# A change to a kernel

A Trainium2 kernel in Tile. Each change is traced through the code before it is run; then its result is given, and at the end why.

## The inputs

From the reference program:

~~~python
D_MODEL = 1024
BATCH = 1
SEQ = 1024
DEPTH = 1
HEAD_DIM = 64
N_Q_HEADS = 8
N_KV_HEADS = 2
Q_REP = N_Q_HEADS // N_KV_HEADS
ATTN_WIDTH = N_Q_HEADS * HEAD_DIM
KV_WIDTH = N_KV_HEADS * HEAD_DIM
WINDOW = 128
ATTN_BLOCK = 128
N_GMLP_GROUPS = 8
GMLP_WIDTH = D_MODEL - ATTN_WIDTH
GMLP_GROUP_DIM = GMLP_WIDTH // N_GMLP_GROUPS
CHUNK = 128
MIX_WIDTH = ATTN_WIDTH + GMLP_WIDTH
IN_WIDTH = ATTN_WIDTH + 2 * KV_WIDTH + 2 * GMLP_WIDTH
N_EXPERTS = 32
TOP_K = 4
D_FF = D_MODEL
SWIGLU_LIMIT = 7.0
SWIGLU_ALPHA = 1.702
MOE_BLOCK = 128
LN_EPS = 1e-5
DEEPNORM_ALPHA = (2.0 * DEPTH) ** 0.25
DEEPNORM_BETA = (8.0 * DEPTH) ** -0.25
NEG_INF = -1e30
kernel_name = "hybrid_swa_sink_gmlp_moe_deepnorm"
~~~

The reference program's inputs, by name, type and shape:

~~~text
x: float32 [1, 1024, 1024]
w_in: float32 [1, 1024, 1792]
b_in: float32 [1, 1792]
sinks: float32 [1, 8]
ln_v_g: float32 [1, 512]
ln_v_b: float32 [1, 512]
w_spatial: float32 [1, 8, 128, 128]
b_spatial: float32 [1, 8, 128]
w_out: float32 [1, 1024, 1024]
b_out: float32 [1, 1024]
ln1_g: float32 [1, 1024]
ln1_b: float32 [1, 1024]
w_router: float32 [1, 1024, 32]
b_router: float32 [1, 32]
w_gate: float32 [1, 32, 1024, 1024]
b_gate: float32 [1, 32, 1024]
w_up: float32 [1, 32, 1024, 1024]
b_up: float32 [1, 32, 1024]
w_down: float32 [1, 32, 1024, 1024]
b_down: float32 [1, 32, 1024]
ln2_g: float32 [1, 1024]
ln2_b: float32 [1, 1024]
~~~

## The kernel

This version passes the check below. Parts that the changes do not touch are left out, as marked.

~~~python
import math
from contextlib import ExitStack
import concourse.bass as bass
import concourse.tile as tile
from concourse import mybir
from concourse._compat import with_exitstack
F32 = mybir.dt.float32
F32R = mybir.dt.float32r
F16 = mybir.dt.float16
I32 = mybir.dt.int32
AF = mybir.ActivationFunctionType
OP = mybir.AluOpType
AX = mybir.AxisListType
PSUM = bass.MemoryType.PSUM
DRAM = bass.MemoryType.DRAM
S, D, NB = 1024, 1024, 8
# ... lines 17 to 21 left out
NE = 32
# ... lines 23 to 25 left out
CAP = [256, 244, 216, 204, 192, 186, 180, 172, 164, 160, 154, 150, 148, 144, 140, 136,
# ... lines 27 to 42 left out
CAP = [CAP[r] for r in ORDER]
NFL = NE * 12
def whole(m):
    return (m + 15) // 16 * 16
class Layer:
    def __init__(self, tc, ctx, a):
        self.tc, self.nc, self.a = tc, tc.nc, a
        self.base = ctx.enter_context(tc.tile_pool(name="base", bufs=1))
        self.dram = ctx.enter_context(tc.tile_pool(name="dram", bufs=1, space=DRAM))
    def consts(self):
# ... lines 53 to 78 left out
        nc.gpsimd.tensor_scalar(self.dummy[:, 1:2], self.dummy[:, 0:1], -1.0, None, op0=OP.mult)
# ... lines 80 to 114 left out
    def mixer(self):
# ... lines 116 to 123 left out
        with ExitStack() as right:
            def pool(n):
                return right.enter_context(tc.tile_pool(name=n, bufs=1, side="right"))
            self.pl = pool("pl")
            with ExitStack() as main:
                self.px, self.pwt = (main.enter_context(tc.tile_pool(name=n, bufs=1, side="right")) for n in ("px", "pwt"))
                raw = ExitStack()
                self.prw = raw.enter_context(tc.tile_pool(name="prw", bufs=1, side="right"))
                self.project(raw)
        self.pb = self.left.enter_context(tc.tile_pool(name="pb", bufs=1))
# ... lines 134 to 137 left out
    def project(self, raw):
        tc, nc, a = self.tc, self.nc, self.a
        px, pl, pwt, prw, ps = self.px, self.pl, self.pwt, self.prw, self.ps
# ... lines 141 to 151 left out
        def split_w(n):
            t = RW.pop(n)
# ... lines 154 to 160 left out
            W.setdefault(units[n][0], []).append((wh, wl))
# ... lines 162 to 170 left out
        def t_mm(i):
            h = seq[i][0]
            (wh, wl), = W.pop(i)
            pt = ps.tile([128, 512], F32, name="psp", bufs=2)
# ... lines 175 to 179 left out
        def t_out(i, pt):
# ... lines 181 to 183 left out
            if pc[0] == "q":
                nc.scalar.activation(self.q[:, c, hs], pt, AF.Identity, bias=self.bT[:, c:c + 1])
            elif pc == "k":
                for z in range(2):
                    zs = slice(64 * z, 64 * z + 64)
                    nc.vector.tensor_scalar(self.kbd[zs, z, hs], pt[zs], self.bT[zs, c:c + 1], None, op0=OP.add)
            elif pc == "v":
                vt = pl.tile([128, 4, 128], F32, name="vt", bufs=1)
                nc.scalar.activation(vt.rearrange("p a b -> p (a b)"), pt, AF.Identity, bias=self.bT[:, c:c + 1])
                def back():
                    pv = ps.tile([128, 4, 128], F32, name="pst", bufs=2)
                    for t in range(4):
                        nc.tensor.transpose(pv[:, t], vt[:, t], self.iden)
                    nc.vector.tensor_copy(self.v[:, 4 * h:4 * h + 4], pv)
                slots.setdefault(i + 1, []).append(back)
            else:
                nc.scalar.activation(self.u[:, c - 6, hs], pt, AF.Gelu_apprx_tanh, bias=self.bT[:, c:c + 1])
        def m_block(i, t, w):
            h, pc = seq[i]
            b, n = 4 * h + t, int(pc[1])
            pm = ps.tile([128, 512], F32, name="psp", bufs=2)
            ts = slice(128 * t, 128 * t + 128)
            for k in range(8):
                wh, wl = w[k // 4]
                nc.tensor.matmul(pm[:, :256], xh[h, k][:, ts], wh[:, k % 4], start=(k == 0), stop=False)
                nc.tensor.matmul(pm[:, :256], xl[h, k][:, ts], wh[:, k % 4], start=False, stop=False)
                nc.tensor.matmul(pm[:, :256], xh[h, k][:, ts], wl[:, k % 4], start=False, stop=(k == 7))
            g = self.g[:, b, 256 * n:256 * n + 256]
            nc.vector.tensor_add(g, pm[:, :256], self.bvg[:, 256 * n:256 * n + 256])
# ... lines 213 to 216 left out
        def ln1(b):
# ... lines 218 to 221 left out
            nc.vector.tensor_reduce(st[:, 0], g, axis=AX.X, op=OP.add)
            nc.vector.tensor_scalar(st[:, 1], st[:, 0], 1.0 / 64, None, op0=OP.mult)
            nc.vector.tensor_sub(g, g, bc(st[:, 1]))
            nc.scalar.activation(sq, g, AF.Square)
        def ln2(b):
            g, st, sq = LN[b]
            nc.vector.tensor_reduce(st[:, 2], sq, axis=AX.X, op=OP.add)
            nc.vector.tensor_scalar(st[:, 2], st[:, 2], 1.0 / 64, EPS, op0=OP.mult, op1=OP.add)
            nc.gpsimd.tensor_tensor(st[:, 3], st[:, 2], self.mhalf, op=OP.pow)
        def ln3(b):
            g, st, sq = LN.pop(b)
# ... lines 233 to 236 left out
        slots = {}
        def later(i, f, *x):
            slots.setdefault(i, []).append(lambda: f(*x))
# ... lines 240 to 272 left out
        for i, (h, pc) in enumerate(seq):
# ... lines 274 to 279 left out
            else:
                w = W.pop(i)
# ... lines 282 to 299 left out
            for f in slots.pop(i, []):
# ... lines 301 to 319 left out
    def stages(self):
        nc, a, p, ps = self.nc, self.a, self.pk, self.ps
# ... lines 322 to 331 left out
        def scores_mm(b, c):
            k0 = max(b - 1, 0) * 128
            nk = 256 if b else 128
            pp = PS[b, c] = ps.tile([128, 2, 256], F32, name="psc", bufs=2)
            nc.tensor.matmul(pp[:, :, :nk], self.q[:, c, 128 * b:128 * b + 128], self.kbd[:, :, k0:k0 + nk],
                             start=True, stop=True)
        def scores_max(b, c):
# ... lines 339 to 344 left out
            s, st, pp = P[b], ST[b], PS.pop((b, c))
            for z in range(2):
                i = 2 * c + z
                nc.vector.tensor_tensor_reduce(out=s[:, c, z, :nk], in0=pp[:, z, :nk], in1=m0, scale=0.125,
                                               scalar=self.sink[:, i:i + 1], op0=OP.add, op1=OP.max,
                                               accum_out=st[:, 0, i:i + 1])
        def exps(b):
            nk = 256 if b else 128
            s, st = P[b], ST[b]
            nc.vector.tensor_scalar(st[:, 1], st[:, 0], -1.0, None, op0=OP.mult)
            nc.vector.tensor_add(st[:, 2], self.sink, st[:, 1])
            for i in range(8):
                nc.scalar.activation(s[:, i // 2, i % 2, :nk], s[:, i // 2, i % 2, :nk], AF.Exp, bias=st[:, 1, i:i + 1],
                                     accum_out=st[:, 3, i:i + 1])
            nc.scalar.activation(st[:, 2], st[:, 2], AF.Exp)
        def weigh(b):
            nk = 256 if b else 128
            s, st = P[b], ST.pop(b)
            nc.vector.tensor_add(st[:, 4], st[:, 3], st[:, 2])
            nc.vector.reciprocal(st[:, 4], st[:, 4])
            for i in range(8):
                nc.vector.tensor_scalar(s[:, i // 2, i % 2, :nk], s[:, i // 2, i % 2, :nk], st[:, 4, i:i + 1], None,
                                        op0=OP.mult)
        def turn(b):
            s = P.pop(b)
            for i, kb in blocks(b):
                for z in range(2):
                    pp = ps.tile([128, 4, 128], F32, name="pst", bufs=2)
# ... lines 373 to 375 left out
                    nc.scalar.copy(t, pp)
# ... lines 377 to 380 left out
        def attend_mm(b):
            mh, ml = mixed(b)
            po = PS[b] = ps.tile([128, 4, 128], F32, name="pso", bufs=2)
            n = len(blocks(b))
            for i, kb in blocks(b):
                for z in range(2):
                    nc.tensor.matmul(po[64 * z:64 * z + 64], self.v[:, kb, 64 * z:64 * z + 64], PT.pop((b, i, z)),
                                     start=(i == 0), stop=(i == n - 1))
            nc.scalar.copy(mh[:, 0:4], po)
        def attend_ml(b):
            mh, ml = MX[b]
            nc.vector.tensor_sub(ml[:, 0:4], PS.pop(b), mh[:, 0:4].bitcast(F32))
        def gate(b):
            mh, ml = mixed(b)
            pg = ps.tile([128, 4, 128], F32, name="pso", bufs=2)
# ... lines 396 to 404 left out
        def gate_cp(b):
            mh, ml = mixed(b)
            sg = PS.pop((b, "g"))
            nc.scalar.copy(mh[:, 4:8], sg)
            nc.vector.tensor_sub(ml[:, 4:8], sg, mh[:, 4:8].bitcast(F32))
        for f in (scores_mm, scores_max, exps, gate_cp, weigh, turn, attend_mm, attend_ml, gate):
            setattr(self, f.__name__, f)
    def start_out(self):
        tc, nc, a = self.tc, self.nc, self.a
        pt = self.pt = self.left.enter_context(tc.tile_pool(name="pt", bufs=1))
# ... lines 415 to 424 left out
    def weights(self):
# ... lines 426 to 428 left out
        def wo_split(m):
            w = self.wo[m]
            n, cs = m // 4, slice(128 * (m % 4), 128 * (m % 4) + 128)
            nc.scalar.activation(woh[n][:, :, cs], w, AF.Copy)
            nc.vector.tensor_sub(wol[n][:, :, cs], w, woh[n][:, :, cs].bitcast(F32))
            if m < 3:
                self.wo.append(self.wo_piece(m + 5))
# ... lines 436 to 442 left out
    def blocks(self):
        nc, a = self.nc, self.a
        pb, pt, ps = self.pb, self.pt, self.ps
# ... lines 446 to 448 left out
        l1g = self.row(pb, "ln1_g", D)
        l1b = self.row(pb, "ln1_b", D)
# ... lines 451 to 453 left out
        H, PO, HT, PL, TK, P3, HI = {}, {}, {}, {}, {}, {}, {}
# ... lines 455 to 458 left out
        def out_mm(b, n, ks=(4, 5, 6, 7, 0, 1, 2, 3)):
            mh, ml = MX[b]
            if 4 in ks:
                PO[b, n] = ps.tile([128, 512], F32, name="psp", bufs=2)
# ... lines 463 to 467 left out
        def out_add(b, n):
            x = XB[b]
            cs = slice(512 * n, 512 * n + 512)
            nc.vector.tensor_add(x[:, cs], PO.pop((b, n)), x[:, cs])
            if n == 0:
                HT[b] = pb.tile([128, 2, 6], F32, name="bn", bufs=2), pb.tile([128, 4], F32, name="mv", bufs=2)
            nc.vector.bn_stats(HT[b][0][:, n], x[:, cs])
            if n:
                self.scale1(*HT[b])
# ... lines 477 to 491 stand in the diff
                if b == NB - 2:
                    nc.vector.tensor_mul(x, x, l1g)
                nc.vector.tensor_add(x, x, l1b)
# ... lines 495 to 502 stand in the diff
        def norm3a(b):
            hi = HI[b] = pt.tile([128, 2, D], F16, name="t4k", bufs=3)
            nc.scalar.activation(hi[:, 0], XB[b], AF.Copy, scale=HS)
        def norm3b(b, keep=True):
            h, hi = XB[b], HI.pop(b)
            nc.vector.scalar_tensor_tensor(hi[:, 1], h, HS, hi[:, 0], op0=OP.mult, op1=OP.subtract,
                                           accum_out=self.FH[:, b:b + 1])
            nc.sync.dma_start(self.htab[128 * b:128 * b + 128], hi.rearrange("p a d -> p (a d)"))
            if keep:
                keep_h(b)
        def keep_h(b):
            h = XB[b]
            rows = slice(128 * b, 128 * b + 128)
            nc.sync.dma_start(self.h32[rows], h)
            ha = pt.tile([128, D], F32, name="t4k", bufs=3)
            if b < NB - 2:
                nc.gpsimd.tensor_scalar(ha, h, ALPHA, None, op0=OP.mult)
            else:
                nc.scalar.mul(ha, h, ALPHA)
            nc.sync.dma_start(self.acc[rows], ha)
        def route1(b, ns=(0, 1)):
# ... lines 524 to 527 left out
            for n in ns:
                pp = ps.tile([128, 4, 128], F32, name="psc", bufs=2)
# ... lines 530 to 532 left out
                nc.scalar.copy(hT[:, 4 * n:4 * n + 4], pp)
        def route2(b):
            hT = H.pop(b)
            pp = PL[b] = ps.tile([128, 512], F32, name="pst", bufs=2)
# ... lines 537 to 547 left out
        def route3a(b):
            p2 = ps.tile([128, 512], F32, name="psc", bufs=2)
            nc.tensor.matmul(p2[:, :32], PL.pop(b), self.i4, start=True, stop=True)
# ... lines 551 to 555 left out
            nc.gpsimd.tensor_scalar(gt[:, 32:33], t8[:, 0:1], -1.0, None, op0=OP.mult)
            TK[b] = gt, t8, lg
        def route3b(b):
            gt, t8, lg = TK[b]
            nc.scalar.activation(gt[:, 0:32], lg, AF.Exp, bias=gt[:, 32:33])
            nc.scalar.activation(gt[:, 36:40], t8[:, 0:4], AF.Exp, bias=gt[:, 32:33], accum_out=gt[:, 33:34])
# ... lines 562 to 571 left out
        def route4a(b):
            mk = self.M[:, b]
            p3 = P3[b] = ps.tile([128, 512], F32, name="pst", bufs=2)
# ... lines 575 to 579 left out
        def route4p(b):
# ... lines 581 to 583 left out
            nc.vector.scalar_tensor_tensor(sk[:, 0:32], P3.pop(b)[:, :32], 1.0, self.M[:, b], op0=OP.add, op1=OP.mult)
        def route4g(b):
# ... lines 586 to 588 left out
            nc.vector.scalar_tensor_tensor(gt[:, 0:32], gt[:, 0:32], gt[:, 34:35], self.M[:, b], op0=OP.mult, op1=OP.mult)
            nc.vector.tensor_copy(sk[:, 32:64], gt[:, 0:32])
            nc.vector.tensor_sub(gt[:, 0:32], gt[:, 0:32], sk[:, 32:64])
            nc.vector.tensor_scalar(sk[:, 64:96], gt[:, 0:32], G2S, None, op0=OP.mult)
        def early_p(b):
            sk = TK[b][1]
            nc.vector.tensor_tensor(self.prod[:, 0], sk[:, None, 0:32].to_broadcast([128, 2, NE]), self.SR, op=OP.mult)
            nc.vector.tensor_reduce(self.PE[:, b], self.prod[:, 0], axis=AX.X, op=OP.max)
        def route5(b):
            p4 = ps.tile([128, 1024], F16, name="pst", bufs=2)
            nc.tensor.transpose(p4[:96, :128], TK.pop(b), self.iden16)
# ... lines 600 to 606 left out
        for b in range(NB - 1):
# ... lines 608 to 612 left out
            do(norm1, b - 1)
# ... lines 614 to 667 left out
        norm1(b - 1)
# ... lines 669 to 676 left out
        self.places(0, b - 2)
        out_mm(b, 1, (0, 1, 2, 3))
        route1(b - 1)
        self.out.close()
        self.open_more()
        self.loads()
# ... lines 683 to 694 stand in the diff
        norm3a(b)
# ... lines 696 to 709 stand in the diff
        self.places(b - 1, b)
        self.hi(0, 1)
        route4p(b)
        early_p(b)
        self.places(b, b + 1)
        self.rows()
        self.lo(0, 0)
# ... lines 717 to 723 stand in the diff
        for i in (b - 2, b - 1, b):
            route5(i)
        self.loads()
    def open_raw(self):
        p = self.praw = self.held.enter_context(self.tc.tile_pool(name="praw", bufs=1, side="right"))
# ... lines 729 to 739 left out
        self.FL = p.tile([128, NFL], F32, name="FL")
# ... lines 741 to 744 left out
        pv = self.ps.tile([128, 512], F32, name="pst", bufs=2)
        for j in range(2):
            nc.tensor.matmul(pv[:, NE * j:NE * j + NE], self.sel[:32, 0, j:j + 1].to_broadcast([32, 128]), self.iden16[:32, :NE],
                             start=True, stop=True)
        nc.vector.tensor_copy(self.SR, pv[:, :2 * NE].rearrange("p (a e) -> p a e", e=NE))
        self.loads()
    def open_more(self):
# ... lines 752 to 754 left out
        self.XT = [p.tile([128, 2 * D], F16, name=f"xg{i}") for i in range(2)]
        self.nxg = 0
    def choose1(self, b):
        nc = self.nc
        pr = self.pr = self.ps.tile([128, 512], F32, name="pso", bufs=2)
        nc.tensor.matmul(pr[:96, :NE], self.ones16[:, :96], self.cum[:, b], start=True, stop=True)
        for g in range(3):
            nc.tensor.matmul(pr[32 * g:32 * g + 32, 64:65], self.cum[:, b], self.ones16[:, 0:1], start=True, stop=True,
                             tile_position=(0, 32 * g))
    def choose2(self):
        nc, p, pr = self.nc, self.pk, self.pr
# ... lines 766 to 768 left out
        nc.vector.tensor_copy(row, pr[:96, :NE])
        nc.vector.tensor_copy(w[:, 0:1], pr[:96, 64:65])
        nc.vector.scalar_tensor_tensor(eq, row, w[:, 0:1], self.tri, op0=OP.is_equal, op1=OP.mult)
        nc.vector.scalar_tensor_tensor(eq, row, w[:, 0:1], eq, op0=OP.is_gt, op1=OP.add, accum_out=w[:, 1:2])
# ... lines 773 to 778 left out
    def chosen(self):
        nc, p, ps = self.nc, self.base, self.ps
        w, sel = self.chw, self.sel
        pe = ps.tile([128, 512], F32, name="pso", bufs=2)
# ... lines 783 to 785 left out
        nc.vector.scalar_tensor_tensor(w[:32, 2:3], sel[:32, 0, 1:2], -1.0, sel[:32, 0, 0:1], op0=OP.mult, op1=OP.add)
        self.bump = p.tile([32, 3, NE], F16, name="bump")
        for g in range(3):
            nc.vector.tensor_scalar(self.bump[:, g], self.iden[:32, :NE], w[:32, 2:3], 2048.0, op0=OP.mult, op1=OP.mult)
    def ahead(self, b0, b1):
        nc, n = self.nc, b1 - b0
        pv = self.ps.tile([128, 4, 128], F32, name="pso", bufs=2)
        for i in range(n):
            nc.tensor.matmul(pv[:, i // 4, 8 * (i % 4):8 * (i % 4) + 6], self.TS[:, b0 + i],
                             self.sel.rearrange("p a e -> p (a e)"), start=True, stop=True)
        for i in range(0, n, 4):
            m = min(4, n - i)
            v = pv[:, i // 4, :8 * m].rearrange("p (b q) -> p b q", q=8)
# ... lines 799 to 808 left out
    def rows(self):
        nc = self.nc
        ways = []
        for j, o in ((0, 0), (0, 128), (1, 0)):
            ways.append((j, o, min(whole(CAP[j]) - o, 128), self.ps.tile([128, 512], F32, name="pso" if j == 0 else "psc", bufs=2)))
# ... lines 814 to 817 left out
                    nc.tensor.matmul(pt[:m, 0:2], self.iden16[:, :m], self.dum16, start=True, stop=False)
                nc.tensor.matmul(pt[:m, 0:2], self.OHE[:, b, c:c + m], self.V[:, b, 0], start=False, stop=(b == NB - 1))
        for j, o, m, pt in ways:
            t = self.praw.tile([128, 4], F32, name="ixf", bufs=4)
            ix = self.IDX[j, o] = self.praw.tile([128, 1], I32, name="ix", bufs=16)
            nc.vector.tensor_copy(t[:m, 0:2], pt[:m, 0:2])
# ... lines 824 to 830 stand in the diff
            for b in range(NB):
                self.nc.tensor.matmul(pt[:m, 4 * i:4 * i + 4].rearrange("p (a c) -> p a c", c=2), self.OHE[:, b, c:c + m],
                                      self.cols(b, j), start=(b == 0), stop=(b == NB - 1))
        for i, (j, o, m) in enumerate(ways):
            self.weight(j, o, m, pt[:, 4 * i:4 * i + 4])
    def weight(self, j, o, m, src):
        nc, p = self.nc, self.praw
        t = p.tile([128, 4], F32, name="ixf", bufs=4)
        nc.scalar.copy(t[:m, 2:3], src[:m, 2:3])
        gw = self.GW[j, o] = p.tile([128, 1], F32, name="gw", bufs=16)
        nc.scalar.activation(gw[:m], src[:m, 3:4], AF.Identity, scale=1.0 / G2S, bias=t[:m, 2:3])
    def index(self, j, o, m, src):
# ... lines 843 to 845 left out
        nc.scalar.activation(t[:m, 0:1], src[:m, 0:1], AF.Identity, bias=self.dummy[:m, 0:1])
        nc.scalar.activation(ix[:m], src[:m, 1:2], AF.Identity, scale=self.dummy[:m, 1:2], bias=t[:m, 0:1])
    def gather(self, j, o, m, x=None):
        if x is None:
            x = self.XT[self.nxg % 4]
# ... lines 851 to 854 left out
    def hi(self, i, z):
        if z == 0:
            self.W[i] = self.WT[self.nth[i] % 3]
        self.nc.scalar.activation(self.W[i][:, 0, 4 * z:4 * z + 4], self.RAW[i, z], AF.Copy, scale=WS)
    def lo(self, i, z):
        t = self.W[i][:, :, 4 * z:4 * z + 4]
        self.nc.vector.scalar_tensor_tensor(t[:, 1], self.RAW.pop((i, z)), WS, t[:, 0], op0=OP.mult, op1=OP.subtract,
                                            accum_out=self.FL[:, self.nfl:self.nfl + 1])
        self.nfl += 1
    def plan(self):
# ... lines 865 to 871 stand in the diff
                if t % 2:
                    seq += prev[t // 2:t // 2 + 1]
        s, e = NE - 2, NE - 1
        seq += [("g", s, 0), ("d", s - 2, 0), ("u", s, 0), ("d", s - 2, 1), ("g", s, 1), ("d", s - 1, 0), ("u", s, 1),
                ("d", s - 1, 1), ("g", e, 0), ("d", s, 0), ("d", s, 1), ("u", e, 0), ("g", e, 1), ("u", e, 1), None,
                ("d", e, 0), ("d", e, 1)]
        for pc in seq:
            if pc:
                at[pc] = len(pieces)
            pieces.append(pc or (None, 0, 0))
# ... lines 882 to 888 left out
    def loads(self, most=NFL):
        nc, a, E, BI = self.nc, self.a, self.E, self.BI
        end = len(self.halves)
        while self.summed and end <= self.nld < min(self.nfl + len(self.RW), end + NB // 2):
            v = self.nld - end
            w = self.RW[RING[(self.nld - 4) % 7]].rearrange("p (t a) c -> p t (a c)", t=2)
            nc.sync.dma_start(w, self.acc[256 * v:256 * v + 256].rearrange("(t p) c -> p t c", t=2))
            self.X += [w[:, t] for t in range(2)]
            self.nld += 1
        while self.nld < min(self.nfl + len(self.RW), end, most):
            i, z = self.halves[self.nld]
            kind, j, hf = self.pieces[i]
            if j not in E:
                src = self.early[0:1, j:j + 1] if j < 2 else self.slot_e[0:1, j:j + 1]
                E[j] = nc.sync.value_load(src, min_val=0, max_val=NE - 1)
                BI[j] = self.praw.tile([128, 24], F32, name="bi", bufs=6)
                nc.sync.dma_start(BI[j], a["b_e"][bass.ds(E[j], 1)].rearrange("o p c -> p (o c)"))
            w = self.RAW[i, z] = self.RW[self.nld if self.nld < 4 else RING[(self.nld - 4) % 7]]
            nc.sync.dma_start(w, a["w_" + kind][bass.ds(E[j], 1), hf, :, 4 * z:4 * z + 4].rearrange("o p k c -> p (o k) c"))
            self.nld += 1
    def rank(self):
        nc, p, ps = self.nc, self.pm, self.psm
        self.PP = p.tile([128, NB, NE], F16, name="PP")
        w = p.tile([96, 8], F32, name="rkw")
        row = p.tile([128, NE], F32, name="crow")
# ... lines 914 to 920 stand in the diff
        nc.tensor.matmul(pr[:96, 64:65], self.bump.rearrange("p a e -> p (a e)"), self.ones16[:32, 0:1], start=False, stop=True)
        nc.tensor.matmul(pr[:32, 65:66], tot[:, 0], self.ones16[:, 0:1], start=True, stop=True)
        nc.vector.tensor_copy(row, pr[:, :NE])
        nc.vector.tensor_copy(w[:, 0:1], pr[:96, 64:65])
        eq = p.tile([96, NE], F32, name="eq")
        nc.vector.scalar_tensor_tensor(eq, row[:96], w[:, 0:1], self.tri, op0=OP.is_equal, op1=OP.mult)
        nc.vector.scalar_tensor_tensor(eq, row[:96], w[:, 0:1], eq, op0=OP.is_gt, op1=OP.add,
                                       accum_out=w[:, 1:2])
        perm = p.tile([96, 96], F16, name="perm")
        nc.vector.tensor_scalar(perm, self.ibd, w[:, 1:2], None, op0=OP.is_equal)
# ... lines 931 to 937 stand in the diff
        nc.vector.tensor_copy(self.slot_e, pe[0:1, 0:32])
        self.slot_c = p.tile([1, NE], F32, name="slot_c")
        nc.vector.tensor_copy(self.slot_c, pe[0:1, 32:64])
# ... lines 941 to 947 stand in the diff
            for i in range(2):
                nc.scalar.copy(self.V[:, 4 * g:4 * g + 4, 1:, i], pv[:, :, 32 + 32 * i:64 + 32 * i])
    def moe(self):
        tc, nc, a, pm, ps, pmm = self.tc, self.nc, self.a, self.pw, self.psm, self.pm
        IDX, GW, XG, W = self.IDX, self.GW, self.XG, self.W
        XT, HID, YT = {}, {}, {}
        self.XT += [pm.tile([128, 2 * D], F16, name=f"xg{i}") for i in range(2, 4)]
# ... lines 955 to 960 left out
        def onehot(j):
            n = wide(j)
            oh = OH[j] = pm.tile([128, NB, n], F16, name="oh", bufs=1)
            nc.vector.tensor_tensor(oh, self.iota1[:, None, :n].to_broadcast([128, NB, n]),
                                    self.PP[:, :, j:j + 1].to_broadcast([128, NB, n]), op=OP.is_equal)
        def rows_of(j):
            oh = OH.pop(j)
            pt = ps.tile([128, 512], F32, name="pt", bufs=2)
            for i, (o, m) in enumerate(subs(j)):
                m = whole(m)
                p4 = PT[j, o] = pt[:, 4 * i:4 * i + 4]
                for b in range(NB):
                    nc.tensor.matmul(p4[:m].rearrange("p (a c) -> p a c", c=2), oh[:, b, o:o + m], self.cols(b, j), start=(b == 0), stop=(b == NB - 1))
        def index(j):
            for o, m in subs(j):
                src, m = PT.pop((j, o)), whole(m)
# ... lines 977 to 981 left out
        XP = {}
        def xpose(j, o, m):
            if o == 0:
                XT[j] = pm.tile([128, 2, 8, CAP[j]], F16, name=f"xt{j % 2}", bufs=1)
            x = XG.pop((j, o))
            for z in range(2):
                pt = XP[j, o, z] = ps.tile([128, 8, 128], F16, name="pt", bufs=2)
                for k in range(8):
                    nc.tensor.transpose(pt[:, k, :m], x[:m, z * D + 128 * k:z * D + 128 * k + 128],
# ... lines 991 to 997 stand in the diff
            n = 3 * ks[0]
            for k in range(*ks):
                for wz, xz in ((0, 0), (0, 1), (1, 0)):
                    nc.tensor.matmul(out, w[:, wz, k, 128 * fc:128 * fc + 128], x[:, xz, k], start=(n == 0), stop=(n == 23))
                    n += 1
        def bc(t, c0, nf, n):
            return t[:, c0:c0 + nf, None].to_broadcast([128, nf, n])
        def groups(j):
            nf = 4 if CAP[j] <= 128 and j < NE - 1 else 2
            return [(f, nf) for f in range(0, 4, nf)]
        def multiply(i):
            kind, j, hf = pieces[i]
            n = CAP[j]
            w = W.pop(i)
            x = (HID if kind == "d" else XT)[j]
            for f, nf in groups(j):
                pt = ps.tile([128, 512], F32, name="p" + kind, bufs=2)
                pt = PG[kind, j, hf, f] = pt[:, :nf * n].rearrange("p (f n) -> p f n", n=n)
                if (kind, j, hf) != ("d", NE - 1, 0):
                    for q in range(nf):
                        mm(pt[:, q], w, x, f + q)
            if (kind, j, hf) == ("d", NE - 1, 0):
                for q in range(2):
                    for ks in ((0, 4), (4, 8)):
                        for f, nf in groups(j):
                            mm(PG[kind, j, hf, f][:, q], w, x, f + q, ks)
        GV, UV = {}, {}
        def evac(k, out, src, bi, c, nf, n):
            if k == "g":
                for q in range(nf):
                    nc.scalar.activation(out[:, q], src[:, q], AF.Identity, scale=1.0 / (HS * WS), bias=bi[:, c + q:c + q + 1])
            else:
                nc.vector.scalar_tensor_tensor(out, src, 1.0 / (HS * WS), bc(bi, c, nf, n), op0=OP.mult, op1=OP.add)
        def tmp(nm, n, nf):
            return pm.tile([128, 512], F32, name=nm, bufs=2)[:, :nf * n].rearrange("p (f n) -> p f n", n=n)
        def gate1(j, hf, f, nf):
            n, c = CAP[j], 4 * hf + f
            gv = GV[j, c] = tmp("gv", n, nf)
            evac("g", gv, PG.pop(("g", j, hf, f)), BI[j], c, nf, n)
            nc.vector.tensor_scalar(gv, gv, LIMIT, None, op0=OP.min)
        def gate2(j, c):
            nc.scalar.activation(GV[j, c], GV[j, c], AF.Gelu_apprx_sigmoid)
        def glu1(j, hf, f, nf):
            n, c = CAP[j], 4 * hf + f
            if c == 0:
                HID[j] = pm.tile([128, 2, 8, n], F16, name=f"hid{j % 2}", bufs=2)
            uv = UV[j, c] = tmp("uv", n, nf)
            evac("u", uv, PG.pop(("u", j, hf, f)), BI[j], 8 + c, nf, n)
            nc.vector.tensor_scalar(uv, uv, LIMIT, -LIMIT, op0=OP.min, op1=OP.max)
        def glu3(j, c):
            nc.vector.scalar_tensor_tensor(UV[j, c], UV[j, c], 1.0, GV[j, c], op0=OP.add, op1=OP.mult)
        def glu4(j, c, nf):
            nc.scalar.activation(HID[j][:, 0, c:c + nf], UV[j, c], AF.Copy, scale=ZS)
        def glu5(j, c, nf):
            h = HID[j][:, :, c:c + nf]
            nc.vector.scalar_tensor_tensor(h[:, 1], UV[j, c], ZS, h[:, 0], op0=OP.mult, op1=OP.subtract)
        def down(j, hf, f, nf):
            n = CAP[j]
            c = 4 * hf + f
            if c == 0:
                YT[j] = pm.tile([128, 8, wide(j)], F32, name="yt", bufs=1)
                if wide(j) > n:
                    nc.gpsimd.memset(YT[j][:, :, n:], 0.0)
            nc.vector.scalar_tensor_tensor(YT[j][:, c:c + nf, :n], PG.pop(("d", j, hf, f)), 1.0 / (ZS * WS),
                                           bc(BI[j], 16 + c, nf, n), op0=OP.mult, op1=OP.add)
        YP = {}
        def turn(j, o, m):
            m = whole(m)
            for g in range(2):
                pt = YP[j, o, g] = ps.tile([128, 4, 128], F32, name="pt", bufs=2)
                for i in range(4):
                    nc.tensor.transpose(pt[:m, i], YT[j][:, 4 * g + i, o:o + m], self.iden)
        def combine(j, o, m):
            m = whole(m)
            y = pm.tile([128, D], F32, name="y", bufs=2)
            for g in range(2):
                nc.scalar.activation(y[:m, 512 * g:512 * g + 512], YP.pop((j, o, g))[:m].rearrange("p a b -> p (a b)"),
                                     AF.Copy, scale=GW[j, o][:m])
            nc.gpsimd.indirect_dma_start(out=self.acc, out_offset=bass.IndirectOffsetOnAxis(ap=IDX[j, o][:m], axis=0),
                                         in_=y[:m], in_offset=None, compute_op=OP.add)
        TL = NE - 1
        def last1(j):
            m = whole(CAP[j])
            y = self.yl = pm.tile([128, D], F32, name="y", bufs=2)
            for g in range(2):
                cs = slice(512 * g, 512 * g + 512)
                nc.scalar.activation(y[:m, cs], YP.pop((j, 0, g))[:m].rearrange("p a b -> p (a b)"),
                                     AF.Copy, scale=GW[j, 0][:m])
                nc.vector.tensor_add(self.xl[:m, cs], self.xl[:m, cs], y[:m, cs])
        def last2(j):
            m = whole(CAP[j])
            self.sums(self.xl[:m], self.fmv[:m, :, NB], self.junk[:m])
            nc.gpsimd.indirect_dma_start(out=self.acc, out_offset=bass.IndirectOffsetOnAxis(ap=IDX[j, 0][:m], axis=0),
                                         in_=self.yl[:m], in_offset=None, compute_op=OP.add)
        def last3(j):
            m = whole(CAP[j])
            x, mv = self.xl, self.fmv[:, :, NB]
            for g in range(2):
                cs = slice(512 * g, 512 * g + 512)
                nc.vector.scalar_tensor_tensor(x[:m, cs], x[:m, cs], mv[:m, 0:1], self.l2g[:m, cs], op0=OP.add, op1=OP.mult)
                nc.vector.scalar_tensor_tensor(x[:m, cs], x[:m, cs], mv[:m, 2:3], self.l2b[:m, cs], op0=OP.mult, op1=OP.add)
            nc.gpsimd.indirect_dma_start(out=a["out"], out_offset=bass.IndirectOffsetOnAxis(ap=IDX[j, 0][:m], axis=0),
                                         in_=x[:m], in_offset=None)
        n = len(pieces)
        ev = {}
        for j in range(NE):
# ... lines 1104 to 1110 stand in the diff
                    ev.setdefault((max(t - 3 + q, q - 2 if j == 0 else 1), f.__name__), []).append((f, (j, o, m)))
                if j == TL:
                    ev.setdefault((at["d", j, 1] + 2, "turn"), []).append((turn, (j, o, m)))
                    continue
                for f in (turn, combine):
                    ev.setdefault((at["d", j, 1] + 2 + q, f.__name__), []).append((f, (j, o, m)))
        def run(i, *names):
            for nm in names:
                for f, x in ev.pop((i, nm), []):
                    f(*x)
        rank = self.rank()
        next(rank)
        for i in range(-4, n + 4):
            run(i, "index", "turn", "xpose")
# ... lines 1125 to 1133 stand in the diff
            gr = groups(j)
            sp = [(i + LA, z) for z in range(2)] if 1 < i + LA < n and pieces[i + LA][0] else []
            def each(k, fn, *x):
                if kind == k:
                    for f, nf in gr:
                        fn(*[{"j": j, "hf": hf, "f": f, "nf": nf, "c": 4 * hf + f}[q] for q in x])
            for st in SEQ["last" if (kind, j, hf) == ("u", NE - 1, 1) else kind]:
# ... lines 1141 to 1143 left out
                elif st == "l0" or st == "l1":
                    for x in sp[int(st[1]):int(st[1]) + 1]:
                        lo(*x)
                elif st == "g1":
                    each("g", gate1, "j", "hf", "f", "nf")
                elif st == "g2":
                    each("g", gate2, "j", "c")
                elif st == "u1":
                    each("u", glu1, "j", "hf", "f", "nf")
                elif st == "u3":
                    each("u", glu3, "j", "c")
                elif st == "u4":
                    each("u", glu4, "j", "c", "nf")
                elif st == "u5":
                    each("u", glu5, "j", "c", "nf")
                elif st == "d1":
                    each("d", down, "j", "hf", "f", "nf")
                else:
# ... lines 1162 to 1169 stand in the diff
                self.fmv = pmm.tile([128, 4, NB + 1], F32, name="fmv")
                self.xl, self.junk = (x.bitcast(F32) for x in self.XT[2:])
            if i == n - 5:
                self.summed = True
                m = whole(CAP[TL])
                nc.gpsimd.indirect_dma_start(out=self.xl[:m], out_offset=None, in_=self.acc,
                                             in_offset=bass.IndirectOffsetOnAxis(ap=IDX[TL, 0][:m], axis=0))
            self.loads()
# ... lines 1178 to 1183 left out
        assert not ev
    def sums(self, x, mv, junk):
        nc, m = self.nc, x.shape[0]
        nc.scalar.activation(junk, x, AF.Copy, accum_out=mv[:, 3:4])
        nc.scalar.mul(mv[:, 0:1], mv[:, 3:4], -1.0 / D)
        nc.scalar.activation(junk, x, AF.Square, bias=mv[:, 0:1], accum_out=mv[:, 1:2])
        nc.gpsimd.tensor_scalar(mv[:, 1:2], mv[:, 1:2], 1.0 / D, EPS, op0=OP.mult, op1=OP.add)
        nc.gpsimd.tensor_tensor(mv[:, 2:3], mv[:, 1:2], self.mhalf[:m, 0:1], op=OP.pow)
    def first_norm(self, f, b):
        nc, a = self.nc, self.a
        x, mv = self.X[b], self.fmv[:, :, b]
        if f == "s":
            self.sums(x, mv, self.junk)
        else:
            nc.vector.scalar_tensor_tensor(x, x, mv[:, 0:1], self.l2g, op0=OP.add, op1=OP.mult)
            nc.vector.scalar_tensor_tensor(x, x, mv[:, 2:3], self.l2b, op0=OP.mult, op1=OP.add)
            nc.sync.dma_start(a["out"][128 * b:128 * b + 128], x)
    def flags(self, pm):
        nc = self.nc
        bad = pm.tile([128, NFL + NB], F32, name="bad")
        nc.vector.tensor_scalar(bad[:, :NFL], self.FL, 0.0, 0.0, op0=OP.mult, op1=OP.not_equal)
        nc.vector.tensor_scalar(bad[:, NFL:], self.FH, 0.0, 0.0, op0=OP.mult, op1=OP.not_equal)
        bs = pm.tile([128, 1], F16, name="bads")
        nc.vector.tensor_reduce(bs, bad, axis=AX.X, op=OP.max)
        pt = self.psm.tile([128, 512], F32, name="pt", bufs=2)
        nc.tensor.matmul(pt[:, 0:1], self.ones16, bs, start=True, stop=True)
        self.ok = pm.tile([128, 1], F32, name="okf")
        nc.vector.tensor_scalar(self.ok, pt[:, 0:1], 0.5, None, op0=OP.is_lt)
        self.flag = pm.tile([1, 4], I32, name="flag")
        most = pm.tile([1, 1], F32, name="most")
        nc.vector.tensor_scalar(self.over[:, NE:], self.ok[0:1], -1.0, 1.0, op0=OP.mult, op1=OP.add)
# ... lines 1215 to 1217 left out
    def rescue(self):
        tc, nc, a, pm = self.tc, self.nc, self.a, self.pm
        flag, ok = self.flag, self.ok
        some = nc.values_load(flag[0:1, 0:1], min_val=0, max_val=S)
        with tc.If(some > 0):
            with tc.tile_pool(name="rq", bufs=1) as p, tc.tile_pool(name="psq2", bufs=1, space=PSUM) as ps:
# ... lines 1224 to 1227 left out
                nc.vector.tensor_scalar(first, first, ok, None, op0=OP.mult)
# ... lines 1229 to 1243 left out
                with tc.If(allr > 0):
                    for b in range(NB):
                        x = p.tile([128, D], F32, name="x", bufs=2)
                        nc.sync.dma_start(x, self.h32[128 * b:128 * b + 128])
                        nc.vector.tensor_scalar(x, x, ALPHA, None, op0=OP.mult)
                        nc.sync.dma_start(self.acc[128 * b:128 * b + 128], x)
                nk = nc.values_load(which[0:1, 0:1], min_val=0, max_val=NE * NB)
                with tc.For_i(0, nk, 1):
                    nc.vector.tensor_scalar(step, nb, cur[:, 0:1], None, op0=OP.is_le)
                    nc.vector.tensor_reduce(cur[:, 1:2], step, axis=AX.X, op=OP.add)
                    nc.vector.tensor_copy(which[:, 1:2], cur[:, 1:2])
                    nc.vector.tensor_scalar(cur[:, 0:1], cur[:, 0:1], 1.0, None, op0=OP.add)
                    j = nc.values_load(which[0:1, 1:2], min_val=0, max_val=NE - 1)
                    self.block(p, ps, j, first[:, bass.ds(j, 1)])
                self.norm_rows(*(p.tile([128, D], F32, name=n) for n in ("l2g", "l2b")))
                with tc.tile_pool(name="pf", bufs=1) as self.pf:
                    self.final()
    def block(self, p, ps, j, past):
# ... lines 1262 to 1267 left out
        at = p.tile([128, 1], F32, name="at")
# ... lines 1269 to 1273 left out
        nc.vector.tensor_scalar(io, self.iota1[:, :128], at, None, op0=OP.add)
        nc.vector.tensor_scalar(past, at, 128.0, None, op0=OP.add)
        oh = p.tile([128, NB, 128], F16, name="oh")
        for b in range(NB):
            nc.vector.tensor_scalar(oh[:, b], io, pj[:, b:b + 1], None, op0=OP.is_equal)
        pt = ps.tile([128, 512], F32, name="pa", bufs=1)
        for b in range(NB):
            nc.tensor.matmul(pt[:, :4], oh[:, b], vj[:, b], start=(b == 0), stop=(b == NB - 1))
# ... lines 1282 to 1284 left out
        nc.vector.scalar_tensor_tensor(t[:, 0:1], t[:, 1:2], self.dummy[:, 1:2], t[:, 0:1], op0=OP.mult, op1=OP.add)
        nc.vector.tensor_scalar(ix, t[:, 0:1], self.dummy[:, 0:1], None, op0=OP.add)
        gw = p.tile([128, 1], F32, name="gw")
        nc.vector.scalar_tensor_tensor(gw, t[:, 3:4], 1.0 / G2S, t[:, 2:3], op0=OP.mult, op1=OP.add)
# ... lines 1289 to 1291 left out
        def turn(src, name):
            dst = p.tile([128, NB, 128], F32, name=name)
            for g in range(2):
                pp = ps.tile([128, 4, 128], F32, name="pb", bufs=2)
# ... lines 1296 to 1299 left out
        def product(kind, hf, rhs, name):
            w = p.tile([128, 8, 512], F32, name="w", bufs=2)
            nc.sync.dma_start(w, a["w_" + kind][bass.ds(e, 1), hf].rearrange("o p k c -> p (o k) c"))
            pp = ps.tile([128, 4, 128], F32, name=name, bufs=1)
# ... lines 1304 to 1311 left out
        for hf in range(2):
            pg = product("g", hf, xT, "pg")
            pu = product("u", hf, xT, "pu")
            gv = p.tile([128, 4, 128], F32, name="gv")
            uv = p.tile([128, 4, 128], F32, name="uv")
            nc.vector.tensor_add(gv, pg, bc(4 * hf))
            nc.vector.tensor_scalar(gv, gv, LIMIT, None, op0=OP.min)
            nc.scalar.activation(gv, gv, AF.Gelu_apprx_sigmoid)
            nc.vector.tensor_add(uv, pu, bc(8 + 4 * hf))
            nc.vector.tensor_scalar(uv, uv, LIMIT, -LIMIT, op0=OP.min, op1=OP.max)
            nc.vector.scalar_tensor_tensor(hid[:, 4 * hf:4 * hf + 4], uv, 1.0, gv, op0=OP.add, op1=OP.mult)
        yt = p.tile([128, 8, 128], F32, name="yt")
        for hf in range(2):
            py = product("d", hf, hid, "pg")
            nc.vector.tensor_add(yt[:, 4 * hf:4 * hf + 4], py, bc(16 + 4 * hf))
        y = turn(lambda i: yt[:, i], "yr")
        nc.vector.tensor_scalar(y, y, gw, None, op0=OP.mult)
        nc.gpsimd.indirect_dma_start(out=self.acc, out_offset=bass.IndirectOffsetOnAxis(ap=ix, axis=0),
                                     in_=y.rearrange("p a b -> p (a b)"), in_offset=None, compute_op=OP.add)
# ... lines 1331 to 1335 left out
    def final(self):
# ... lines 1337 to 1339 left out
        mv = p.tile([128, 4, NB], F32, name="mv")
        def col(k, b):
            return mv[:, k, b:b + 1]
        def stats(b):
            for n in range(2):
                nc.vector.bn_stats(st[:, b, n], x[b][:, 512 * n:512 * n + 512])
            nc.vector.bn_aggr(mv[:, 0:2, b], st[:, b])
            nc.vector.tensor_scalar(col(1, b), col(1, b), EPS, None, op0=OP.add)
            nc.gpsimd.tensor_tensor(col(2, b), col(1, b), self.mhalf[:, 0:1], op=OP.pow)
        def scale(b):
            if b in self.BY_DVE:
                nc.vector.scalar_tensor_tensor(x[b], x[b], col(0, b), self.l2g, op0=OP.subtract, op1=OP.mult)
                nc.vector.scalar_tensor_tensor(x[b], x[b], col(2, b), self.l2b, op0=OP.mult, op1=OP.add)
            else:
                nc.vector.tensor_scalar(col(3, b), col(0, b), col(2, b), -1.0, op0=OP.mult, op1=OP.mult)
                nc.scalar.activation(x[b], x[b], AF.Identity, scale=col(2, b), bias=col(3, b))
# ... lines 1356 to 1358 left out
        def add(b):
# ... lines 1360 to 1364 left out
        for i in range(NB + 3):
            for f, d in ((stats, 0), (scale, 1), (mul, 2), (add, 3)):
                if 0 <= i - d < NB:
                    f(i - d)
    def scale1(self, st, mv):
        nc = self.nc
        nc.vector.bn_aggr(mv[:, 0:2], st)
        nc.vector.tensor_scalar(mv[:, 1:2], mv[:, 1:2], EPS, None, op0=OP.add)
        nc.gpsimd.tensor_tensor(mv[:, 2:3], mv[:, 1:2], self.mhalf[:, 0:1], op=OP.pow)
    def scale2(self, mv):
        self.nc.vector.tensor_scalar(mv[:, 3:4], mv[:, 0:1], mv[:, 2:3], -1.0, op0=OP.mult, op1=OP.mult)
    def run(self):
        tc = self.tc
        with tc.manual_schedule():
# ... lines 1379 to 1381 left out
            self.keep = self.held.enter_context(tc.tile_pool(name="keep", bufs=1, side="right"))
            with ExitStack() as self.left:
                self.pk = self.left.enter_context(tc.tile_pool(name="pk", bufs=1))
                self.ps = self.left.enter_context(tc.tile_pool(name="psx", bufs=1, space=PSUM))
                self.mixer()
            with tc.tile_pool(name="pm", bufs=1) as self.pm:
                with tc.tile_pool(name="pw", bufs=1) as self.pw, tc.tile_pool(name="psm", bufs=1, space=PSUM) as self.psm:
# ... lines 1389 to 1394 left out
def lay(x, w_in, b_in, sinks, ln_v_g, ln_v_b, w_spatial, b_spatial, w_out, b_out, ln1_g, ln1_b, w_router, b_router, w_gate, b_gate,
# ... lines 1396 to 1420 left out
    bias = np.stack([b_gate[0], b_up[0], b_down[0]], 1).reshape(NE, 24, 128)
    d["b_e"] = c(bias.transpose(0, 2, 1))
    slots = np.full((3, 32, 3, NE), -1.0, np.float32)
# ... lines 1424 to 1441 left out
~~~

## The check

Each version is built for the chip and then run in the instruction-level simulator with its race detector on. The run must end, and the outputs must be finite and agree with the reference within bounds. A version can fail by a data race, a semaphore race, a deadlock, NaN or inf, wrong values, a read of memory that it has not written, or a refusal by the build. The simulator fills memory that was never written with NaN and refuses most reads of bytes that still belong to an earlier tile. Tile gives a tile its slot at its first write; tiles of one tag take their slots in the order in which the code first writes them, while other ready work may be reordered; a deadlock over slots is found when the kernel is built.

## Change 1, to the kernel above

~~~diff
--- before.py
+++ after.py
@@ -477,15 +477,16 @@
         def norm1(b):
             x = XB[b]
             st, mv = HT.pop(b)
-            self.scale2(mv)
             if b < NB - 1:
+                self.scale2(mv)
                 nc.scalar.activation(x, x, AF.Identity, scale=mv[:, 2:3], bias=mv[:, 3:4])
                 if b < NB - 2:
                     nc.gpsimd.tensor_mul(x, x, l1g)
                 return
             for n in range(2):
                 cs = slice(512 * n, 512 * n + 512)
-                nc.scalar.activation(x[:, cs], x[:, cs], AF.Identity, scale=mv[:, 2:3], bias=mv[:, 3:4])
+                nc.vector.scalar_tensor_tensor(x[:, cs], x[:, cs], mv[:, 0:1], l1g[:, cs], op0=OP.subtract, op1=OP.mult)
+            HT[b] = mv
         def norm2(b):
             x = XB[b]
             if b < NB - 1:
@@ -495,8 +496,7 @@
                 return
             for n in range(2):
                 cs = slice(512 * n, 512 * n + 512)
-                nc.vector.tensor_mul(x[:, cs], x[:, cs], l1g[:, cs])
-                nc.vector.tensor_add(x[:, cs], x[:, cs], l1b[:, cs])
+                nc.vector.scalar_tensor_tensor(x[:, cs], x[:, cs], HT[b][:, 2:3], l1b[:, cs], op0=OP.mult, op1=OP.add)
         def norm3(b):
             norm3a(b)
             norm3b(b)
@@ -683,12 +683,12 @@
         out_add(b, 1)
         norm3a(b - 1)
         route2(b - 1)
+        norm1(b)
         route2b(b - 1)
-        norm1(b)
-        norm3b(b - 1, False)
         route4a(b - 2)
         route3a(b - 1)
         norm2(b)
+        norm3b(b - 1, False)
         route1(b, (0,))
         route4p(b - 2)
         early_p(b - 2)
@@ -696,14 +696,15 @@
         route1(b, (1,))
         route3b(b - 1)
         keep_h(b - 1)
+        norm3b(b, False)
         self.hi(0, 0)
         self.places(b - 2, b - 1)
         route4a(b - 1)
         route2(b)
         route2b(b)
-        norm3b(b, False)
         route3a(b)
         route3b(b)
+        keep_h(b)
         route4p(b - 1)
         early_p(b - 1)
         route4a(b)
@@ -717,7 +718,6 @@
         self.hi(1, 0)
         self.lo(0, 1)
         self.loads()
-        keep_h(b)
         self.hi(1, 1)
         for i in (b - 2, b - 1, b):
             route4g(i)
@@ -824,7 +824,7 @@
             nc.vector.scalar_tensor_tensor(ix[:m], t[:m, 1:2], self.dummy[:m, 1:2], t[:m, 0:1], op0=OP.mult, op1=OP.add)
             self.gather(j, o, m, self.WT[2][:, 0, :4].rearrange("p k c -> p (k c)") if o else None)
     def weights_of(self):
-        pt = self.psm.tile([128, 512], F32, name="pt", bufs=2)
+        pt = self.psm.tile([128, 512], F32, name="pd", bufs=2)
         ways = [(j, o, min(whole(CAP[j]) - o, 128)) for j, o in ((0, 0), (0, 128), (1, 0))]
         for i, (j, o, m) in enumerate(ways):
             c = j * whole(CAP[0]) + o
@@ -865,7 +865,7 @@
         pieces, at = self.pieces, self.at = [], {}
         seq = []
         for s in range(0, NE - 2, 2):
-            own = [(k, j, hf) for hf in range(2) for j in (s, s + 1) for k in "gu"]
+            own = [(k, j, hf) for hf in range(2) for k in "gu" for j in (s, s + 1)]
             prev = [("d", j, hf) for j in (s - 2, s - 1) for hf in range(2)] if s else []
             for t, pc in enumerate(own):
                 seq.append(pc)
@@ -914,7 +914,7 @@
         tot = p.tile([128, 3, NE], F16, name="tot")
         nc.vector.tensor_copy(tot, self.cum[:, NB:NB + 1].to_broadcast([128, 3, NE]))
         yield
-        pr = ps.tile([128, 512], F32, name="pt", bufs=2)
+        pr = ps.tile([128, 512], F32, name="pd", bufs=2)
         nc.tensor.matmul(pr[:, :NE], self.ones16, tot[:, 0], start=True, stop=False)
         nc.tensor.matmul(pr[:, :NE], self.ones16[:32], self.bump[:, 0], start=False, stop=True)
         nc.tensor.matmul(pr[:96, 64:65], tot.rearrange("p a e -> p (a e)"), self.ones16[:, 0:1], start=True, stop=False)
@@ -931,7 +931,7 @@
         cnt = p.tile([32, 1], F16, name="cnt")
         nc.vector.tensor_copy(cnt, pr[:32, 65:66])
         yield
-        pe = ps.tile([128, 512], F32, name="pt", bufs=2)
+        pe = ps.tile([128, 512], F32, name="pd", bufs=2)
         nc.tensor.matmul(pe[0:1, 0:32], self.ecol, perm[0:32, 0:32], start=True, stop=True)
         nc.tensor.matmul(pe[0:1, 32:64], cnt, perm[0:32, 0:32], start=True, stop=True)
         self.slot_e = p.tile([1, NE], I32, name="slot_e")
@@ -941,7 +941,7 @@
         self.over = p.tile([1, NE + 1], F32, name="over")
         nc.gpsimd.tensor_sub(self.over[:, 0:NE], self.slot_c, self.first)
         for g in range(2):
-            pv = ps.tile([128, 4, 128], F32, name="pt", bufs=2)
+            pv = ps.tile([128, 4, 128], F32, name="pd", bufs=2)
             for i in range(4):
                 nc.tensor.matmul(pv[:, i, :96], self.TS[:, 4 * g + i], perm, start=True, stop=True)
             nc.vector.tensor_copy(self.PP[:, 4 * g:4 * g + 4], pv[:, :, 0:32])
@@ -991,7 +991,7 @@
                                         self.iden16[:m, :m])
         def xcopy(j, o, m):
             for z in range(2):
-                nc.scalar.copy(XT[j][:, z, :, o:o + m], XP.pop((j, o, z))[:, :, :m])
+                (nc.vector.tensor_copy if j == 0 and z else nc.scalar.copy)(XT[j][:, z, :, o:o + m], XP.pop((j, o, z))[:, :, :m])
         pieces, at, BI, hi, lo = self.pieces, self.at, self.BI, self.hi, self.lo
         OH, PT, PG = {}, {}, {}
         def mm(out, w, x, fc, ks=(0, 8)):
@@ -1104,7 +1104,7 @@
             t = at["g", j, 0]
             t0 = 3 * j - 5
             for k, (f, d) in enumerate(((onehot, 11), (rows_of, 10), (index, 9), (gather, 8)) if j > 1 else ()):
-                i = j - 1 + k // 2 if j < 4 else max(t - d, t0 + k)
+                i = j - 2 + k // 2 if j < 4 else max(t - d, t0 + k)
                 ev.setdefault((i, f.__name__), []).append((f, (j,)))
             for q, (o, m) in enumerate(subs(j)):
                 for f in (xpose, xcopy):
@@ -1125,9 +1125,10 @@
             if i == -4:
                 next(rank)
             if i == -1:
-                for z in range(2):
-                    lo(1, z)
-                    self.loads()
+                lo(1, 0)
+                next(rank, None)
+                lo(1, 1)
+                self.loads()
             if i == 4:
                 self.weights_of()
             kind, j, hf = pieces[i - 1] if 0 < i <= n else (None, 0, 0)
@@ -1162,8 +1163,6 @@
                     run(i, st)
             if 0 <= i < n and pieces[i][0]:
                 multiply(i)
-            if i == 0:
-                next(rank, None)
             run(i, "rows_of")
             if i == n - 7:
                 self.norm_rows(*(x.bitcast(F32) for x in self.XT[:2]))
~~~

### Trace

1. The hunks in order.
 - `norm1`/`norm2`: for block 7 the ACT normalise becomes two DVE `scalar_tensor_tensor` passes. It touches `mv` (tag "mv", bufs=2), `HT[7]`, `l1g`, `l1b`.
 - `blocks`, three hunks: `norm1(b)` and `norm3b(b, False)` move earlier, `norm3b(b - 1, False)` later, `keep_h(b)` earlier. They touch `t4k` (bufs=3), `htab`, `h32`, `acc`.
 - `weights_of` and `rank`, four tiles: PSUM tag "pt" becomes "pd".
 - `plan`: the order of `own` changes from g,u per expert to g,g,u,u.
 - `xcopy`: for j == 0, z == 1 the copy goes to DVE.
 - Events: for j = 2, 3 the routing starts one trip earlier.
 - Loop: the third `next(rank)` moves from i == 0 to i == -1, and one `loads()` is dropped there.

2. Does block 7 still get a full normalisation? `norm1(7)` computes (x - mv0)·l1g, and `norm2(7)` multiplies by `HT[b][:, 2:3]` and adds `l1b`. `mv[:, 2:3]` is the pow result written in `scale1`, called from `out_add(b, 1)` before `norm1(b)`. `HT[b] = mv` restores the popped entry before `norm2(b)` reads it. Column 3, which `scale2` no longer writes, has no reader for b = 7. Algebraically the value is the same. Operands are SBUF tensors with [P, 1] fp32 scalars, legal on DVE.

3. Do the moved calls starve `t4k`? First writes now run hi6 (`norm3a(b - 1)`), H7 (`route1(b, (0,))`), hi7 (`norm3a(b)`), ha6 (`keep_h(b - 1)`), ha7 (`keep_h(b)`). With three slots, ha6 needs the slot of hi6. That one is freed by the `htab` DMA of `norm3b(b - 1, False)`, issued before `norm3a(b)`. `norm3b(b, False)` pops `HI[7]` after `norm3a(b)` filled it, and still precedes the gathers in `rows()`. This closes.

4. Does "pd" hold the moved tiles? The tags of `psm` are pt, pg, pu, pd, two banks each: 8 banks of 2 KiB per partition, which the Trainium skill's PSUM page gives as the whole. No tag is added. `rank` takes pr, pe, pv, pv in turn. pr's last reader is the `cnt` copy, emitted before pe is written; the first pv needs pr's slot and the second needs pe's, whose last reader is the `slot_c` copy, emitted earlier. `weights_of` runs at i == 4, before any "d" piece. This closes.

5. Is `PP` ready for the earlier `onehot`? `rank` has two yields: `next` before the loop reaches the first, i == -4 the second, i == -1 finishes it. `onehot(2)` has i = 2 - 2 + 0 = 0, after that. `rows_of(2)` is also at 0, at the end of the trip; `index` and `gather` for 2 are at 1. Whether `SEQ[None]` lists "onehot" lies in left-out lines, so nothing is concluded there.

6. The new piece numbers. For s = 0 `prev` is empty, so pieces 0..7 are g0, g1, u0, u1 (hf 0), then g0, g1, u0, u1 (hf 1). Hence (u,0,1) is piece 6 and (u,1,1) piece 7. For s = 2 the list starts g2 at 8, g3 at 9, d(0,0) at 10, u2 at 11, u3 at 12, d(0,1) at 13. Formerly (u,0,1) was piece 5, g2 was 8 and g3 was 11.

7. When are the transposed inputs replaced? Events sit at `max(t - 3 + q, q - 2 if j == 0 else 1)` with `t = at["g", j, 0]`. For j = 1, t = 1 gives trip 1; xpose and xcopy come before `multiply(1)`, if `xcopy` is in the stage list as it had to be for trip 1 before. For j = 2, q = 0: trip 5. For j = 3, q = 0: 9 - 3 = trip 6.

 `XT[j]` is `name=f"xt{j % 2}", bufs=1`, so `XT[2]` takes the single slot of `XT[0]`. Its first write is `xcopy(2, 0, m)` at trip 5, on ACT, since `j == 0 and z` is false. `XT[0]` is read by `x = (HID if kind == "d" else XT)[j]` in `multiply(6)`, emitted at trip 6. Thus the trip-5 copy waits for trip-6 matmuls.

8. Is such an inversion fatal in itself? In the order before the change, (u,0,1) was piece 5 and `xcopy(2)` was at trip 5, also emitted before `multiply(5)`. ACT waited for a matmul that PE reached right after the transposes of the same trip. So waiting on later-emitted work is not by itself a cycle; what PE has to pass before `multiply(6)` decides.

9. PE's path to `multiply(6)`. At trip 5 `run(i, "index", "turn", "xpose")` emits `xpose(2, 0, m)`, which makes `XP[2, 0, 0]` and `XP[2, 0, 1]`, both "pt" with bufs=2: both slots are now held. `multiply(5)` is (g,1,1), using pg. At trip 6 the same `run` line comes first and emits `xpose(3, 0, m)` (and a second part of j = 2, if it has one), whose first tile needs a "pt" slot. Only then does the trip reach `multiply(i)` with i = 6.

 Who frees that slot? `XP.pop((j, o, z))` in `xcopy(2)`, the sole reader of the tile. That copy is the first write of `XT[2]` and waits for the slot of `XT[0]`, held until `multiply(6)`.

10. The cycle: transposes of `xpose(3)` (or of j = 2's second part) on PE wait for "pt"; "pt" waits for `xcopy(2)`; `xcopy(2)` waits for the release of `xt0`; that release waits for `multiply(6)`, which stands behind those transposes on PE. Could another "pt" user loosen it? `rank` and `weights_of` moved to "pd", but the tag has two slots and one xpose fills both. Could PE take `multiply(6)` first? The body runs under `tc.manual_schedule()`, and the PSUM page states that matmuls start and complete in program order. An escape would need the builder to lift the matmuls over the transposes.

11. Does the old order avoid this? There the xpose for j = 3 was at trip 8, after (u,1,1) at 7, and `multiply(5)` followed `xpose(2)` with no further "pt" request between them. So the cycle is new and comes from the `plan` hunk.

 In steady state, with the base at g_s, (u,s,1) is at base + 9 and xpose of s + 2 at base + 12 - 3 = base + 9. The matmul follows at once there, so the prologue is the tight place.

12. The remaining places. `xcopy` for j = 0 on DVE reads one PSUM tensor and writes F16 to SBUF, which is legal. In `loads`, pieces 0 and 1 now need E[0] and E[1], both taken from `early`, whose writer is in left-out lines; the first 16 halves belong to j < 2, and `slot_e` is written before the `loads()` at i == -1.

13. Weighing. The normalisation, tag and rank changes show no fault. The slot cycle between `xt0` and "pt" at trips 5 and 6 follows from printed lines and does not depend on timing. The forecast is a deadlock over slots, found when the kernel is built; the one doubt is how freely the builder may reorder PE work.

Verdict before the run: it deadlocks (chance of passing: 10 in 100).

### Result

The version deadlocked.

~~~text
DeadlockException: Deadlock detected!
Tile gv_3898 (needed by I-3899, InstActivation from kernel.py::1028) is waiting for a slot of tag 'gv' (without tag= or offset=, a tile's tag is its name) of pool 'pw' (bufs=2); all of that tag's slots are held by gv_3742, gv_3746.
Tile pu_4043 (needed by I-4044, InstMatmult from kernel.py::1001) is waiting for a slot of tag 'pu' (without tag= or offset=, a tile's tag is its name) of pool 'psm' (bufs=2); all of that tag's slots are held by pu_3915, pu_3964.
If the tiles on a line above must be live at the same time, raise bufs= for their tag or give some of them another tag.
  line 1437, in kernel: with tile.TileContext(nc) as tc:
~~~

## Trying a fix

The message names slots of "gv" and "pu". In the new `own`, (g,0,0), (g,1,0), (u,0,0), (u,1,0) are pieces 0 to 3. Likely both experts take two groups per piece, so gv_3742 and gv_3746 are expert 0's gates, live until `glu3(0, ...)` of piece 2. gv_3898 is expert 1's first gate; its clamp in `gate1` stands on DVE before the `glu1` of piece 2. DVE thus cannot reach `glu3`, and pu_3915 and pu_3964 stay unread while pu_4043, for piece 3, waits. The `plan` line set this off. A repair must consume one expert's gates before the next one's. Four gv slots would cost 4 KiB more per partition and leave the xt0 cycle of steps 9 and 10; restoring the order removes both.

~~~diff
--- before.py
+++ after.py
@@ -866,5 +866,5 @@
         seq = []
         for s in range(0, NE - 2, 2):
-            own = [(k, j, hf) for hf in range(2) for k in "gu" for j in (s, s + 1)]
+            own = [(k, j, hf) for hf in range(2) for j in (s, s + 1) for k in "gu"]
             prev = [("d", j, hf) for j in (s - 2, s - 1) for hf in range(2)] if s else []
             for t, pc in enumerate(own):
~~~

Each g piece is again followed by its u piece, so two gv slots suffice, and (u,0,1) returns to piece 5, before the transposes that need xt0. The earlier routing for experts 2 and 3 stays: onehot at trips 0 and 1, gathers at 1 and 2, after `rank` ends at -1. The remaining risk is a data race or wrong value in the block 7, `rank` or routing moves, which the build deadlock hid; their printed orders look closed. Chance of passing: 85 in 100.

The patched version passed the check.

The run confirms that the restored `own` line cures the deadlock; it was not run on a chip. It gives up the `plan` hunk. "Likely both experts" guessed at `CAP`: `ways` has one block for expert 1, likely one group, so for this pair a third `gv` slot may suffice, against "A repair must consume". The `CAP` values of later pairs depend on left-out lines, and a third slot would leave the `xt0` cycle. "before the transposes that need xt0" is false: `multiply(5)` follows `xpose(2)`, and `xcopy(2)` needs that slot. The other hunks passed only together.

## Why change 1 failed

The deciding rule, from the message and the check: a tile's first write needs a free slot of its tag, and one tag's tiles take slots in code order. A slot is freed only by its tile's last use, for a gate `glu3`. The message shows that under `manual_schedule()` expert 0's `glu1` and `glu3` did not overtake expert 1's clamp, which stood earlier on DVE. The old order put u0 between the two experts' gates, so two slots sufficed.

On a chip. The build stops while the instructions are being ordered, so no program exists and nothing reaches a chip.

The trace in hindsight. Right outcome, wrong cause. Step 6 had the decisive order g0, g1, u0, u1, but no step counted `gv` slots against bufs=2. The blame on the `plan` hunk holds; the `xt0`/"pt" cycle of steps 9 to 11 is not what the message names. That cycle was not run alone: recounted, `multiply(6)` does follow the trip 6 transposes. The patched version lacks it: (u,0,1) is piece 5 and `xpose(3)` is at trip 8. Steps 5, 7 and 12 rested on left-out lines; step 10 left the builder's reordering open.

To carry over. When a change reorders pieces so that more tiles are produced before the consumer that frees them, count for each tag how many tiles stay live across that gap, with the groups per piece, against `bufs`.
